# A change to a kernel

A Trainium2 kernel in raw Bass. Each change is traced through the code before it is run; then its result is given, and at the end why.

## The inputs

From the reference program:

~~~python
D_MODEL = 1024
BATCH = 1
SEQ = 512
DEPTH = 1
N_MEM = 256
MIX_WIDTH = D_MODEL
DA_WIDTH = MIX_WIDTH // 2
CV_WIDTH = MIX_WIDTH - DA_WIDTH
DA_HEADS = 4
DA_VDIM = DA_WIDTH // DA_HEADS
DA_QKDIM = DA_VDIM // 2
ROT_DIM = DA_QKDIM // 4
ROPE_THETA = 500000.0
Q_BLOCK = 128
CV_KERNEL = 31
X_HEADS = 4
X_HEAD_DIM = D_MODEL // X_HEADS
D_FF = 2816
FFN_KERNEL = 3
EPS = 1e-6
Q_COLS = DA_HEADS * 2 * DA_QKDIM
K_COLS = DA_HEADS * 2 * DA_QKDIM
V_COLS = DA_HEADS * DA_VDIM
CV_COLS = 2 * CV_WIDTH
IN_COLS = Q_COLS + K_COLS + V_COLS + CV_COLS
SB_HEADS = 8
SB_HEAD_DIM = 128
SB_WIDTH = SB_HEADS * SB_HEAD_DIM
SB_BLOCK = 128
GDN_HEADS = 8
GDN_HEAD_DIM = 128
GDN_WIDTH = GDN_HEADS * GDN_HEAD_DIM
GDN_CONV = 4
GDN_CHUNK = 64
PEER_HEADS = 8
PEER_N_KEYS = 128
PEER_N_EXPERTS = PEER_N_KEYS * PEER_N_KEYS
PEER_D_KEY = 256
PEER_HALF = PEER_D_KEY // 2
PEER_TOPK = 16
PEER_TOKEN_BLOCK = 128
IN_WIDTH = 3 * SB_WIDTH + 3 * GDN_WIDTH + GDN_WIDTH + 2 * GDN_HEADS + 2 * D_MODEL
def setup_inputs(seed=0):
    out = dict(first_inputs(seed))
    for name, value in second_inputs(seed + 1).items():
        if name != "x":
            out[name + "_2"] = value
    return out
def setup_inputs(seed=0):
    import zlib
    import numpy as np
    out = dict(_drawn_inputs(seed))
    spreads = {}
    factors = {'subln_g': 3.09,
     'cv_ln_g': 3.518,
     'cv_ln_b': 3.933,
     'norm_cross_g': 8.0,
     'norm_mem_g': 7.666,
     'norm_ffn_g': 2.794,
     'mix_norm_w_2': 2.962,
     'sb_q_norm_w_2': 25.807,
     'sb_k_norm_w_2': 25.842,
     'gdn_out_norm_w_2': 15.914,
     'ffn_norm_w_2': 26.24}
    for name, (base, spread) in spreads.items():
        noise = np.random.default_rng([zlib.crc32(name.encode()), seed]).standard_normal(out[name].shape)
        drawn = base * np.exp(spread * noise) if base else spread * noise
        out[name] = __import__('jax').numpy.asarray(drawn.astype(out[name].dtype))
    for name, factor in factors.items():
        out[name] = (out[name] * factor).astype(out[name].dtype)
    return out
~~~

## The kernel

This version passes the check below. Parts that the changes do not touch are left out, as marked.

~~~python
import math
from contextlib import ExitStack
import numpy as np
import concourse.bass as bass
from concourse import mybir
P = 128
F32 = mybir.dt.float32
F32R = mybir.dt.float32r
U32 = mybir.dt.uint32
I32 = mybir.dt.int32
ALU = mybir.AluOpType
ACT = mybir.ActivationFunctionType
AX = mybir.AxisListType.X
D = 1024
S = 512
KB = D // P
TB = S // P
NMEM = 256
MB = NMEM // P
EPS = 1e-6
TAPS = 31
FFB = 2816 // P
NH2 = 8
GROUPS = 16
EARLY = 12
BESIDE = (1, 1, 1, 2, 2, 2, 2, 5)
LATE = GROUPS - EARLY
TG = S // 32
NEG = -1e30
CONSTS = {}
# ... lines 31 to 35 left out
N_CONST = _at
PARAMS = {}
# ... lines 38 to 44 left out
N_PARAM = _at
TILE = {}
# ... lines 47 to 52 left out
N_TILES = _at
# ... lines 54 to 56 left out
    def put(name, a):
        o, n = CONSTS[name]
        c[:, o:o + n] = a
# ... lines 60 to 86 left out
    def __init__(self, eng, sem):
        self.eng, self.sem, self.n = eng, sem, 0
    def __call__(self, ins):
        ins.then_inc(self.sem, 1)
        self.n = self.n + 1
        self.eng.wait_ge(self.sem, self.n)
class Side:
    def __init__(self, eng, sems, barrier_name, others):
        self.eng, self.sems = eng, sems
        self.n = {}
        self.phase, self.me, self.others = 0, barrier_name, others
    def wait(self, name, k=1):
        self.n[name] = self.n.get(name, 0) + k
        self.eng.wait_ge(self.sems(name), self.n[name])
    def at(self, name, value):
        if value > 0:
            self.eng.wait_ge(self.sems(name), value)
    def made(self, name):
        k = self.n.get("made " + name, 0)
        self.n["made " + name] = k + 1
        return k
    def prime(self, name, k=1):
        self.eng.drain().then_inc(self.sems(name), k)
    def arrive(self):
        self.phase += 1
        self.eng.drain().then_inc(self.sems(self.me), 1)
    def meet(self):
        self.arrive()
        for o in self.others:
            self.eng.wait_ge(self.sems(o), self.phase)
def build(nc, a, first=True, second=True):
    with ExitStack() as ctx:
        sem_of = {}
        def sems(name):
            if name not in sem_of:
                sem_of[name] = ctx.enter_context(nc.semaphore(name))
            return sem_of[name]
        def sb(name, shape, dt=F32, on=None):
            return (on or ctx).enter_context(nc.sbuf_tensor("sb_" + name, shape, dt))
        ps = [ctx.enter_context(nc.psum_tensor(f"bank{i}", [P, 512], F32)) for i in range(8)]
# ... lines 127 to 138 left out
        def C(name, i=0, n=None):
            o, w = CONSTS[name]
            return cst[:, o + i:o + i + (n or w)]
        def PM(name, i=0, n=1):
            return par[:, PARAMS[name][0] + i:PARAMS[name][0] + i + n]
# ... lines 144 to 146 left out
        def over(spec, inner=()):
            with ExitStack() as e:
                got = {n: sb(n, s, d, on=e) for n, s, d in spec}
                for more in inner:
                    got.update(more())
            return got
        B = {}
# ... lines 154 to 162 left out
        B.update(over([("merged", [P, 8, S], F32)], (
# ... lines 164 to 167 left out
            lambda: over([("gq", [P, 8, S], F32)], (
# ... lines 169 to 172 left out
                lambda: over([("goH", [P, 8, S], F32R), ("goL", [P, 8, S], F32R), ("gg", [P, 8, S], F32)]))))))
        B.update(over([("slots", [P, 3, S], F32)], (
            lambda: over([("qp", [P, 16, S], F32), ("keys", [P, 16, P], F32), ("work", [P, 256], F32),
                          ("cand", [P, 256], F32), ("v12", [P, 2, 16], F32), ("i12", [P, 8, 2, 16], U32),
                          ("cv", [P, 8, 16], F32), ("ci", [P, 8, 16], U32), ("cc", [P, 2, 8, 16], U32),
                          ("cf", [P, 2, 8, 16], F32), ("if12", [P, 8, 2, 16], F32), ("eq", [P, 2048], F32),
                          ("eg", [P, 4, P], F32)]),
            lambda: over([("onehot", [P, 4, 4, P], F32), ("gated", [P, 4, 4, P], F32),
                          ("stage", [P, 2, P, 32], F32)]))))
# ... lines 182 to 186 left out
        W = a["weights"]
        Wl = W[0:n_loop].rearrange("(j s) p f -> j s p f", s=4)
        ident, ones = C("ident"), C("ones")
        def freed(t):
            past = min(max(t - TILE["down"], 0), 22)
            return t // 2 - past // 2
        def tile_ready(E, t, j=None, per=0):
            E.eng.wait_ge(sems(f"tile_done{t % 2}"), t // 2 + 1 if j is None else t // 2 + 1 + per * j)
        def emptied(E, t, j=None, per=0):
            v = freed(t) + 1
            E.eng.wait_ge(sems(f"bank_free{t % 2}"), v if j is None else v + per * j)
        def empties(ins, t):
            ins.then_inc(sems(f"bank_free{t % 2}"), 1)
        def bank(t, w=S):
            return ps[t % 2][:, 0:w]
        def square(E, x, w=S):
            i = E.made("sq")
            E.at("sq_used", i - 3)
            nc.scalar.activation(sq[:, i % 4, 0:w], x, ACT.Square).then_inc(sems("sq_ready"), 1)
        def norm_act(E, groups, nk, src, nt=TB, split=False, squared=False, when=None, **_):
            w = nt * P
            for g in range(0 if squared else groups):
                for k in range(nk):
                    if when:
                        when(k)
                    square(E, src(g, k), w)
            root_act(E, groups * nt)
            if split:
                for g in range(groups):
                    for k in range(nk):
                        hi_part(E, split(g, k)[0], w)
        def root_act(E, m):
            E.wait("var_ready")
            nc.scalar.activation(st[:, 1, 0:m], st[:, 0, 0:m], ACT.Sqrt).then_inc(sems("std_ready"), 1)
        def sum_block(E, first, g=0, nt=TB):
            if first:
                E.at("var_ready", E.made("norm"))
            E.wait("sq_ready")
            i = E.made("sq")
            for t in range(nt):
                o = g * nt + t
                mm = nc.tensor.matmul(ps[2][:, o:o + 1], sq[:, i % 4, t * P:(t + 1) * P], ones[:, 0:1],
                                      start=(first and t == 0), stop=True, skip_group_check=True)
            mm.then_inc(sems("sq_used"), 1)
        def norm_pe(E, groups, nk, src, nt=TB, summed=False, **_):
            w = nt * P
            for g in range(0 if summed else groups):
                for k in range(nk):
                    sum_block(E, g == 0 and k == 0, g, nt)
            for g in range(groups):
                spread_pe(E, w)
        def spread_pe(E, w=S):
            i = E.made("rb")
            E.wait("diag_ready")
            E.at("rb_used", i - 1)
            nc.tensor.matmul(ps[3 + i % 2][:, 0:w], ones, dg[:, i % 2, 0:w],
                             start=True, stop=True).then_inc(sems("rb_ready"), 1)
        def norm_dve(E, chain, groups, nk, src, gain, scale, nt=TB, split=None, dst=None, each="lo_ready"):
            w = nt * P
            root_dve(E, chain, groups, nk, scale, nt)
            diagonal(E, 0, nt)
            held = []
            for g in range(groups):
                if g + 1 < groups:
                    diagonal(E, g + 1, nt)
                spread_out(E, g, nk, src, gain, w, split, dst, each, held)
        def root_dve(E, chain, groups, nk, scale, nt=TB):
            m = groups * nt
            v = nc.vector
            E.wait("sq_used", groups * nk)
            v.tensor_scalar(st[:, 0, 0:m], ps[2][:, 0:m], scale, EPS, ALU.mult, ALU.add).then_inc(sems("var_ready"), 1)
            E.wait("std_ready")
            chain(v.reciprocal(st[:, 2, 0:m], st[:, 1, 0:m]))
            chain(v.tensor_tensor(st[:, 3, 0:m], st[:, 2, 0:m], st[:, 2, 0:m], ALU.mult))
            chain(v.tensor_tensor(st[:, 3, 0:m], st[:, 3, 0:m], st[:, 0, 0:m], ALU.mult))
            chain(v.tensor_scalar(st[:, 3, 0:m], st[:, 3, 0:m], -0.5, 1.5, ALU.mult, ALU.add))
            chain(v.tensor_tensor(st[:, 4, 0:m], st[:, 2, 0:m], st[:, 3, 0:m], ALU.mult))
        def diagonal(E, g, nt=TB):
            i = E.made("diag")
            E.at("rb_ready", i - 1)
            nc.vector.tensor_tensor(dg[:, i % 2, 0:nt * P].rearrange("p (a b) -> p a b", b=P),
                                    ident.unsqueeze(1).to_broadcast([P, nt, P]),
                                    st[:, 4, g * nt:(g + 1) * nt].unsqueeze(2).to_broadcast([P, nt, P]),
                                    ALU.mult).then_inc(sems("diag_ready"), 1)
# ... lines 271 to 295 left out
        def norm_beside_pe(E, b, k):
            for n in (2 * (b % 4), 2 * (b % 4) + 1) if k == 6 else ():
                if b < 4:
                    sum_block(E, n == 0, n)
                else:
                    spread_pe(E)
        def norm_beside_act(E, b, src):
            for g in (2 * b, 2 * b + 1) if b < 4 else ():
                square(E, src(g, 0))
        def norm_beside_dve(E, chain, b, groups, nk, src, gain, scale, dst):
            if b == 4:
                root_dve(E, chain, groups, nk, scale)
                diagonal(E, 0)
            for g in (2 * b - 8, 2 * b - 7) if b >= 4 else ():
                if g + 1 < groups:
                    diagonal(E, g + 1)
                spread_out(E, g, nk, src, gain, S, None, dst, None, None)
        def hi_part(E, H, w=S):
            E.wait("v_ready")
            i = E.made("v")
            nc.scalar.activation(H, tmp[:, i % 4, 0:w], ACT.Copy).then_inc(sems("hi_ready"), 1)
        def lo_part(E, what, w=S, name="lo_ready"):
            i, (H, L) = what
            E.wait("hi_ready")
            nc.vector.tensor_tensor(L, tmp[:, i % 4, 0:w], H.bitcast(F32), ALU.subtract).then_inc(sems(name), 1)
        HS = lambda g, k: (hH[:, k, :], hL[:, k, :])
        X = lambda g, k: xT[:, k, :]
        def main_norm(name):
            return dict(groups=1, nk=KB, src=X, gain=lambda g, k: PM(name, k), scale=1.0 / D, split=HS, each="h_ready")
        def beside(name, gain, scale):
            at = lambda g, k: B[name][:, g, :]
            return dict(groups=8, nk=1, src=at, dst=at, gain=gain, scale=scale)
        NORMS = {
# ... lines 329 to 351 left out
        G = [{}, {}]
# ... lines 353 to 357 left out
        LEVELS = 7
        X_BANK, Y_BANK = (6, 4), (7, 5)
        col = lambda x: slice(x * P, (x + 1) * P)
        def second_pe(E, products, products_and_sums, parts_ready, one_tile, turn, h_hi, h_lo):
# ... lines 362 to 365 left out
            def tiles_beside_norm(name, at=0, after=None):
                for b in range(8):
                    one_tile(TILE[name] + at + b, h_hi, h_lo, ready=lambda k: norm_beside_pe(E, b, k))
                    if after and b:
                        after(b - 1)
                if after:
                    after(7)
            def turn_values(b):
                emptied(E, TILE["sb_qkv"] + 16 + b)
                E.at("sbv_turned", b - 1)
                for t in range(TB):
                    mm = turn(ps[5 + b % 2][:, t * P:(t + 1) * P], B["sbv"][:, b, t * P:(t + 1) * P])
                mm.then_inc(sems("sbv_turn"), 1)
            tiles_beside_norm("sb_qkv", 8)
# ... lines 380 to 383 left out
            def sb_scores(h, kb):
                E.at("sb_L", TB * h - kb)
                E.at("sb_ls", TB * h - kb)
                nc.tensor.matmul(ps[4 + kb][:, 0:qw[kb]], B["sbk"][:, h, kb * P:(kb + 1) * P],
                                 B["sbq"][:, h, kb * P:S], start=True, stop=True).then_inc(sems("sb_z"), 1)
            def sb_sums(h, kb):
                E.at("sb_L", TB * h + TB - kb)
                E.at("sb_la", TB * h - kb)
                if kb == TB - 1:
                    E.at("sb_o_copied", h - 1)
                mm = nc.tensor.matmul(ps[kb][:, 0:qw[kb]], C("low"), B["Lp"][:, offs[kb]:offs[kb] + qw[kb]],
                                      start=True, stop=True)
                for later in range(kb + 1, TB):
                    mm = nc.tensor.matmul(ps[kb][:, P * (later - kb):qw[kb]], ones,
                                          B["Lp"][:, offs[later]:offs[later] + qw[later]],
                                          start=False, stop=True, skip_group_check=True)
                mm.then_inc(sems("sb_S"), 1)
# ... lines 401 to 424 left out
            for t in range(TB):
                mm = turn(ps[5][:, t * P:(t + 1) * P], tmp[:, 0, t * P:(t + 1) * P])
            mm.then_inc(sems("ba_turned"), 1)
            products("gdn_qkv", 8, h_hi, h_lo)
# ... lines 429 to 433 left out
            E.meet()
            for tb in range(TB):
                ts = slice(tb * P, (tb + 1) * P)
                E.at("gd_end", 2 * tb)
                for c in range(2):
                    g = G[c]
                    E.at("gd_setup", 2 * tb + c)
                    for x in range(4):
                        turn(ps[0][:, col(x)], B["gk"][:, 4 * c + x, ts])
                    for x in range(4):
                        mm = turn(ps[1][:, col(x)], B["gv"][:, 4 * c + x, ts])
                    mm.then_inc(sems("gd_turned"), 1)
                    for y in range(2):
# ... lines 447 to 452 left out
                    mm.then_inc(sems("gd_kk"), 1)
                for lv in range(LEVELS):
                    for c in range(2):
                        g = G[c]
                        E.wait("gd_N")
                        if lv == 0 and c == 1:
                            E.at("gd_setup", 2 * tb + 2)
                        if lv:
                            E.wait("gd_T")
                            E.at("gd_R", 14 * tb + 2 * (lv - 1) + c + 1)
                        for x in range(4):
                            mm = pe.matmul(ps[X_BANK[c]][:, col(x)], g["N"][:, x], g["T"][:, x] if lv else ident,
                                           start=True, stop=True)
                        mm.then_inc(sems("gd_X"), 1)
                    for c in range(2 if lv else 0):
                        g = G[c]
                        E.wait("gd_Xc")
                        if lv < LEVELS - 1:
                            for x in range(4):
                                mm = pe.matmul(ps[Y_BANK[c]][:, col(x)], g["R"][:, x], g["X"][:, x], start=True, stop=True)
                            mm.then_inc(sems("gd_Y"), 1)
                        for x in range(4):
                            mm = pe.matmul(ps[X_BANK[c]][:, col(x)], g["X"][:, x], g["R"][:, x], start=True, stop=True)
                        mm.then_inc(sems("gd_YT"), 1)
                for c in range(2):
                    for x in range(4):
                        mm = pe.matmul(ps[c][:, col(x)], B["gk"][:, 4 * c + x, ts], B["state"][:, 4 * c + x], start=True, stop=True)
                    mm.then_inc(sems("gd_kS"), 1)
                for c in range(2):
                    g = G[c]
                    E.wait("gd_rhs")
                    for x in range(4):
                        mm = pe.matmul(ps[2 + c][:, col(x)], g["R"][:, x], g["N"][:, x], start=True, stop=True)
                    mm.then_inc(sems("gd_v"), 1)
                for c in range(2):
                    g = G[c]
                    E.wait("gd_vc")
                    for x in range(4):
                        pe.matmul(ps[4 + c][:, col(x)], B["state"][:, 4 * c + x], g["er"][:, x], start=True, stop=False)
                        mm = pe.matmul(ps[4 + c][:, col(x)], g["X"][:, x], g["aT"][:, x], start=False, stop=True)
                    mm.then_inc(sems("gd_o"), 1)
                    for x in range(4):
                        mm = pe.matmul(ps[6 + c][:, col(x)], g["kw"][:, x], g["X"][:, x], start=True, stop=True)
                    mm.then_inc(sems("gd_S"), 1)
            E.arrive()
            tiles_beside_norm("z")
            products("gate_gdn", 8, h_hi, h_lo)
            E.at("gz_done", 8)
            products("branch_gdn", 8, lambda k: B["goH"][:, k, :], lambda k: B["goL"][:, k, :])
            E.arrive()
            products_and_sums("out2", ready=lambda k: E.wait("merged_parts"))
            norm_pe(E, summed=True, **NORMS["ffn2"])
            E.arrive()
            products("wq", 16, h_hi, h_lo, ready=parts_ready)
            E.meet()
            t0 = TILE["peer"]
            pe.wait_ge(sems("keys_in"), 16)
            def key_scores(u):
                tb, h = u // 8, u % 8
                E.at("tk_read", 2 * (u - 1))
                for c in range(2):
                    mm = pe.matmul(ps[2 + u % 2][:, c * P:(c + 1) * P], B["qp"][:, 2 * h + c, tb * P:(tb + 1) * P],
                                   B["keys"][:, 2 * h + c, :], start=True, stop=True)
                mm.then_inc(sems("tk_scores"), 1)
            def turn_slots(tb):
                for c in range(3):
                    E.wait("tk_expert")
                    E.at("slots_copied", 3 * tb + c)
                    turn(ps[4][:, 0:P], B["eg"][:, c]).then_inc(sems("slots_turned"), 1)
            n = 0
            key_scores(0)
            for u in range(32):
                if u + 1 < 32:
                    key_scores(u + 1)
                for _ in range(BESIDE[u % 8]):
                    one_tile(t0 + n, h_hi, h_lo)
                    n += 1
                if u % 8 == 0 and u:
                    turn_slots(u // 8 - 1)
            turn_slots(3)
            E.meet()
            E.prime("gb_product")
            with pe.Fori(0, TG) as j:
                for r in range(8):
                    pe.wait_ge(sems("gb_rows"), 8 * j + (r + 1))
                    pe.wait_ge(sems("gb_copied"), 8 * j + max(r - 2, 1))
                    for x in range(4):
                        mm = pe.matmul(ps[2 + r % 4][:, x * P:(x + 1) * P], B["gated"][:, r % 4, x], B["onehot"][:, r % 4, x],
                                       start=True, stop=True)
                    mm.then_inc(sems("gb_product"), 1)
                    if r % 4 == 3:
                        one_tile(t0 + n + r // 4, h_hi, h_lo, S, j, 2)
            E.arrive()
            def v_tile(t, z, before, j, step, per_turn):
                def weighed(k):
                    if before is not None:
                        m = before + k + 2
                        pe.wait_ge(sems("pz_ready"), m + per_turn * j)
                one_tile(t, lambda k: B["pzH"][:, z, k, :], lambda k: B["pzL"][:, z, k, :], S, j, step, ready=weighed)
            t0 += 8 * EARLY
            with pe.Fori(0, LATE) as j:
                for e in range(8):
                    one_tile(t0 + e, h_hi, h_lo, S, j, 16)
                for d in range(8):
                    v_tile(t0 + 8 + d, 0, 0 if d == 0 else None, j, 16, 8)
            t0 += 16 * LATE
            with pe.Fori(0, EARLY // 2) as j:
                for i in range(2):
                    for d in range(8):
                        v_tile(t0 + 8 * i + d, 1 - i, 8 * (LATE + i) if d == 0 else None, j, 16, 16)
            E.meet()
        def second_act(E, eng, copy_tiles, squares_behind):
            if not first:
                eng.wait_ge(sems("x_in"), 16)
            def normed(k):
                if first and k < KB - 1:
                    E.wait("x_normed")
                elif first:
                    E.at("rb_used", 1 + 1 + 4 + 1 + 1 + 1 + 1)
            norm_act(E, when=normed, **NORMS["mix2"])
            E.meet()
            copy_tiles("sb_qkv", 8, lambda b: B["sbq"][:, b, :])
            for at, name, norm in ((8, "sbk", "sb_q"), (16, "sbv", "sb_k")):
                emptied(E, TILE["sb_qkv"] + at - 2)
                emptied(E, TILE["sb_qkv"] + at - 1)
                for b in range(8):
                    norm_beside_act(E, b, NORMS[norm]["src"])
                    copy_tiles("sb_qkv", 1, lambda _: B[name][:, b, :], at=at + b)
                    if b == 3:
                        root_act(E, 8 * TB)
            E.meet()
            for h in range(NH2 + 2):
                if h < NH2:
                    t_all = sb_t[h % 2]
# ... lines 587 to 594 left out
                if h >= 2:
                    E.wait("sb_o")
                    act.activation(B["sbq"][:, h - 2, :], ps[3][:, :], ACT.Copy).then_inc(sems("sb_o_copied"), 1)
                if 1 <= h <= NH2:
                    for kb in reversed(range(TB)):
# ... lines 600 to 604 left out
            for h in range(NH2):
                act.activation(B["oH"][:, h, :], B["sbq"][:, h, :], ACT.Copy).then_inc(sems("hi_ready"), 1)
            E.meet()
            copy_tiles("gate_sb", 8, lambda b: B["merged"][:, b, :], func=ACT.Sigmoid)
# ... lines 609 to 619 left out
            for i in range(25):
# ... lines 621 to 625 left out
                if 8 <= i < 24:
                    if i % 8 < 4:
                        E.at("g_silu", i // 8 * 8 - 8 + 2 * (i % 8) + 2)
                    norm_beside_act(E, i % 8, NORMS["l2_q" if i < 16 else "l2_k"]["src"])
                if i < 24:
                    t = TILE["gdn_qkv"] + i
                    tile_ready(E, t)
                    E.at("gconv", i - 3)
                    empties(act.activation(B["gpad"][:, i % 4, 3:S + 3], bank(t), ACT.Copy), t)
                if 8 <= i < 24 and i % 8 == 3:
                    root_act(E, 8 * TB)
                if 1 <= i <= 24:
                    E.at("gconv", i)
                    to = B[("gq", "gk", "gv")[(i - 1) // 8]][:, (i - 1) % 8, :]
                    act.activation(to, to, ACT.Silu).then_inc(sems("g_silu"), 1)
            E.meet()
            bank4 = lambda m: ps[m][:, :].rearrange("p (x t) -> p x t", x=4)
            for tb in range(TB):
                for c in range(2):
                    g = G[c]
                    E.at("gd_rows", 2 * (2 * tb + c) + 1)
                    E.at("gd_end", 2 * tb)
                    act.activation(g["er"], bank4(4), ACT.Exp).then_inc(sems("gd_er"), 1)
                    E.wait("gd_dT")
                    act.activation(g["X"], g["X"], ACT.Exp).then_inc(sems("gd_dTe"), 1)
                for lv in range(1, LEVELS):
                    for c in range(2):
                        E.at("gd_X", 14 * tb + 2 * lv + c + 1)
                        act.activation(G[c]["X"], bank4(X_BANK[c]), ACT.Copy).then_inc(sems("gd_Xc"), 1)
                for c in range(2):
                    E.wait("gd_v")
                    act.activation(G[c]["X"], bank4(2 + c), ACT.Copy).then_inc(sems("gd_vc"), 1)
            E.meet()
            for b in range(9):
                if b < 8:
                    norm_beside_act(E, b, NORMS["gdn"]["src"])
                    copy_tiles("z", 1, lambda _: B["gg"][:, b, :], at=b, func=ACT.Silu)
                if b == 3:
                    root_act(E, 8 * TB)
                for g in (2 * b - 10, 2 * b - 9) if b >= 5 else ():
                    E.at("gz", g + 1)
                    act.activation(B["goH"][:, g, :], B["gq"][:, g, :], ACT.Copy).then_inc(sems("hi_ready"), 1)
            copy_tiles("gate_gdn", 8, lambda b: B["gg"][:, b, :], func=ACT.Sigmoid)
            for b in range(8):
                E.wait("merged")
                act.activation(hH[:, b, :], B["merged"][:, b, :], ACT.Copy).then_inc(sems("hi_ready"), 1)
            E.meet()
            squares_behind("out2")
            norm_act(E, squared=True, **NORMS["ffn2"])
            eng.dma_start(B["keys"][:], a["keys"].rearrange("n d k -> d n k")).then_inc(sems("keys_in"), 16)
            E.meet()
            copy_tiles("wq", 16, lambda b: B["qp"][:, b, :])
            E.meet()
            t0 = TILE["peer"]
            def early_gelu(n, slot, used, at, j=None, per=0):
                t = t0 + n
                tile_ready(E, t, j, per)
                if j is not None or used:
                    eng.wait_ge(sems(f"spilled{slot}"), 16 * used if j is None else 16 * used + 16 * j)
                act.activation(sq[:, slot, :], bank(t), ACT.Gelu).then_inc(sems(f"bank_free{t % 2}"), 1)
                emptied(E, t, j, per)
                eng.dma_start(at, sq[:, slot, :]).then_inc(sems(f"spilled{slot}"), 16)
            def keep_slots(tb):
                for c in range(3):
                    E.wait("slots_turned")
                    act.activation(B["slots"][:, c, tb * P:(tb + 1) * P], ps[4][:, 0:P], ACT.Copy).then_inc(sems("slots_copied"), 1)
            n = 0
            for u in range(32):
                for _ in range(BESIDE[u % 8]):
                    early_gelu(n, n % 4, n // 4, acts[n])
                    n += 1
                if u % 8 == 0 and u:
                    keep_slots(u // 8 - 1)
                if u % 8 == 7:
                    E.wait("tk_centred")
                    act.activation(B["cv"][:], B["cv"][:], ACT.Exp).then_inc(sems("tk_exp"), 1)
            keep_slots(3)
            E.meet()
            E.prime("gb_copied")
            for jj in range(2):
                E.prime(f"stage_out{jj}", 16)
            acts4 = acts.rearrange("(a b) p t -> a b p t", b=4)
            with eng.Fori(0, TG // 2) as j:
                for jj in range(2):
                    for r in range(8):
                        eng.wait_ge(sems("gb_product"), 16 * j + (8 * jj + r + 2))
                        if r == 0:
                            eng.wait_ge(sems(f"stage_out{jj}"), 16 * j + 16)
                        ins = act.activation(B["stage"][:, jj, :, 4 * r:4 * r + 4].rearrange("p e t -> p t e"),
                                             ps[2 + r % 4][:, :].rearrange("p (t e) -> p t e", t=4), ACT.Copy)
                        ins.then_inc(sems("gb_copied"), 1)
                        if r % 4 == 3:
                            b = 2 * jj + r // 4
                            early_gelu(n + b, b, n // 4, acts4[bass.ds(j + n // 4, 1), b].rearrange("o p t -> p (o t)"), j, 2)
                    eng.wait_ge(sems("gb_copied"), 16 * j + (8 * jj + 9))
                    eng.dma_start(gates.rearrange("(j s) p e t -> j s p (e t)", s=2)[bass.ds(j, 1), jj].rearrange("o p f -> p (o f)"),
                                  B["stage"][:, jj].rearrange("p e t -> p (e t)")).then_inc(sems(f"stage_out{jj}"), 16)
            for jj in range(2):
                eng.wait_ge(sems(f"stage_out{jj}"), 16 * (TG // 2) + 16)
            for b in range(4):
                eng.wait_ge(sems(f"spilled{b}"), 16 * 2 * EARLY)
            E.meet()
            t0 += 8 * EARLY
            by_group = gates.rearrange("g p (n e) t -> n p g (e t)", e=8)
            with eng.Fori(0, LATE) as j:
                eng.wait_ge(sems("pz_v"), 8 * j + 1)
                eng.dma_start(B["Gt"][:], by_group[bass.ds(j + EARLY, 1)].rearrange("o p g f -> p (o g) f")).then_inc(
                    sems("gates_in"), 16)
                for e in range(8):
                    t = t0 + e
                    tile_ready(E, t, j, 8)
                    n = 8 * j + e
                    if e >= 2:
                        eng.wait_ge(sems("pz_v"), n)
                    act.activation(sq[:, e % 2, :], bank(t), ACT.Gelu).then_inc(sems(f"bank_free{t % 2}"), 1)
                    if e >= 1:
                        eng.wait_ge(sems("pz_v"), n + 1)
                        act.activation(B["pzH"][:, 0, e - 1, :], tmp[:, (e - 1) % 4, :], ACT.Copy).then_inc(sems("pz_hi"), 1)
                eng.wait_ge(sems("pz_v"), 8 * j + 9)
                act.activation(B["pzH"][:, 0, 7, :], tmp[:, 3, :], ACT.Copy).then_inc(sems("pz_hi"), 1)
            gh = gates.rearrange("g p (n f e) t -> n f p g (e t)", f=2, e=4)
            ah = acts.rearrange("(n f e) p t -> n f p e t", f=2, e=4)
            def load_half(i, f, j=None):
                m = 8 * (LATE + i - 1) + 4 * f + 4 + 1
                eng.wait_ge(sems("pz_v"), m if j is None else m + 16 * j)
                gsrc = gh[i, f] if j is None else gh[bass.ds(2 * j + i, 1), f].rearrange("o p g x -> p (o g) x")
                asrc = ah[i, f] if j is None else ah[bass.ds(2 * j + i, 1), f].rearrange("o p e t -> p (o e) t")
                eng.dma_start(B["Gt"][:, :, 4 * f:4 * f + 4, :].rearrange("p g e t -> p g (e t)"), gsrc).then_inc(sems(f"half_in{f}"), 16)
                eng.dma_start(B["Ga"][:, 4 * f:4 * f + 4, :], asrc).then_inc(sems(f"half_in{f}"), 16)
            def early_hi(i, j=None, load=None):
                for e in range(8):
                    m = 8 * (LATE + i) + e + 2
                    eng.wait_ge(sems("pz_v"), m if j is None else m + 16 * j)
                    act.activation(B["pzH"][:, (i + 1) % 2, e, :], tmp[:, e % 4, :], ACT.Copy).then_inc(sems("pz_hi"), 1)
                    if load is not None and e % 4 == 3:
                        load_half(load, e // 4, j)
# ... lines 762 to 769 left out
        def second_dve(E, eng, chain, add_tiles):
# ... lines 771 to 856 left out
            wide = lambda ap: ap.unsqueeze(1).to_broadcast(bc)
            for tb in range(TB):
                ts = slice(tb * P, (tb + 1) * P)
                gs = lambda m, c: B["ga"][:, m, tb, 4 * c:4 * c + 4].unsqueeze(2).to_broadcast(bc)
                def next_level(c, lv):
                    g = G[c]
                    v.tensor_tensor(g["N"], g["LT"], wide(C("levels", lv * P, P)), ALU.mult).then_inc(sems("gd_N"), 1)
                for c in range(2):
                    g = G[c]
                    h = slice(4 * c, 4 * c + 4)
                    E.at("gd_rows", 2 * (2 * tb + c))
                    v.tensor_tensor(d4(0), wide(C("upi")), gs(1, c), ALU.mult).then_inc(sems("gd_diag"), 1)
                    v.tensor_tensor(d4(1), wide(ident), gs(0, c), ALU.mult).then_inc(sems("gd_diag"), 1)
# ... lines 870 to 881 left out
                    chain(v.tensor_tensor(g["aT"], g["aT"], wide(C("upi")), ALU.mult))
                    E.at("gd_rows", 2 * (2 * tb + c) + 2)
                    v.tensor_tensor(g["LT"], g["LT"], bank4(5), ALU.mult).then_inc(sems("gd_setup"), 1)
                    E.wait("gd_setup")
                    next_level(c, 0)
                for lv in range(LEVELS):
                    for c in range(2):
                        g = G[c]
                        E.at("gd_X", 14 * tb + 2 * lv + c + 1)
                        if lv == 0:
                            v.tensor_tensor(g["T"], wide(ident), bank4(X_BANK[c]), ALU.subtract).then_inc(sems("gd_T"), 1)
                            v.tensor_tensor(g["R"], wide(ident), g["N"], ALU.subtract).then_inc(sems("gd_R"), 1)
                            E.at("gd_R", 14 * tb + c + 1)
                        if lv < LEVELS - 1:
                            next_level(c, lv + 1)
# ... lines 897 to 917 left out
            def gated_lo(g):
                E.wait("hi_ready")
                v.tensor_tensor(B["goL"][:, g, :], B["gq"][:, g, :], B["goH"][:, g, :].bitcast(F32), ALU.subtract).then_inc(sems("gz_done"), 1)
# ... lines 921 to 931 left out
            def merged_lo(b):
                E.wait("hi_ready")
                v.tensor_tensor(hL[:, b, :], B["merged"][:, b, :], hH[:, b, :].bitcast(F32), ALU.subtract).then_inc(sems("merged_parts"), 1)
# ... lines 935 to 950 left out
            for u in range(32):
                tb, h = u // 8, u % 8
                E.wait("tk_scores")
                for c in range(2):
# ... lines 955 to 978 left out
                eq = B["eq"][:].rearrange("p (n i) -> p n i", i=16)
                E.at("slots_turned", 3 * tb)
                for c in range(2):
                    E.at("tk_expert", 3 * tb + c)
                    chain(v.tensor_tensor(eq, B["cf"][:, c].rearrange("p h s -> p (h s)").unsqueeze(2).to_broadcast([P, P, 16]),
                                          C("iota", 0, 16).unsqueeze(1).to_broadcast([P, P, 16]), ALU.is_equal))
                    e4 = B["eq"][:].rearrange("p (h s i) -> p h s i", h=8, i=16)
                    chain(v.tensor_tensor(e4, e4, B["if12"][:, :, c].unsqueeze(2).to_broadcast([P, 8, 16, 16]), ALU.mult))
                    v.tensor_reduce(B["eg"][:, c], eq, AX, ALU.add).then_inc(sems("tk_expert"), 1)
                cvs = B["cv"][:]
                chain(v.tensor_copy(B["eg"][:, 3, 0:8], B["cv"][:, :, 0]))
                v.tensor_tensor(cvs, cvs, B["eg"][:, 3, 0:8].unsqueeze(2).to_broadcast([P, 8, 16]), ALU.subtract).then_inc(sems("tk_centred"), 1)
                E.wait("tk_exp")
                chain(v.tensor_reduce(B["eg"][:, 3, 8:16], cvs, AX, ALU.add))
                chain(v.reciprocal(B["eg"][:, 3, 16:24], B["eg"][:, 3, 8:16]))
                v.tensor_tensor(B["eg"][:, 2].rearrange("p (h s) -> p h s", h=8), cvs,
                                         B["eg"][:, 3, 16:24].unsqueeze(2).to_broadcast([P, 8, 16]), ALU.mult).then_inc(sems("tk_expert"), 1)
            E.meet()
            with eng.Fori(0, TG) as j:
                e1 = B["slots"][:, 0].rearrange("p (j r x) -> p j r x", j=TG, x=4)
                for r in range(8):
                    eng.wait_ge(sems("gb_product"), 8 * j + max(r - 2, 1))
                    v.tensor_tensor(B["onehot"][:, r % 4], C("iota").unsqueeze(1).to_broadcast(bc),
                                    e1[:, bass.ds(j, 1), r].rearrange("p o x -> p (o x)").unsqueeze(2).to_broadcast(bc), ALU.is_equal)
                    for x in range(4):
                        at = lambda c: B["slots"][:, c].rearrange("p (j n) -> p j n", j=TG)[:, bass.ds(j, 1), 4 * r + x]
                        ins = v.tensor_scalar(B["gated"][:, r % 4, x], C("iota"), at(1), at(2), ALU.is_equal, ALU.mult)
                    ins.then_inc(sems("gb_rows"), 1)
# ... lines 1007 to 1059 left out
        ENGINES = ("pe", "act", "dve")
        def side(eng, me):
            return Side(eng, sems, f"{me}_idle", [f"{o}_idle" for o in ENGINES if o != me])
# ... lines 1063 to 1083 left out
            def split_tile(s, t, landed, used, done):
                pool.wait_ge(sems(f"raw_in{s}"), landed)
                if t is None or t >= 2:
                    pool.wait_ge(sems(f"tile_done{s % 2}"), used)
                nc.gpsimd.tensor_tensor(cell[:, 0:1], cell[:, 1:2], cell[:, 1:2], ALU.add)
                nc.gpsimd.tensor_scalar(wH[:, s % 2, :], raw[:, s, :], 1.0, 0.0, ALU.mult, ALU.add).then_inc(
                    sems("weights_hi"), 1)
                pool.wait_ge(sems("weights_hi"), done)
                nc.gpsimd.tensor_tensor(wL[:, s % 2, :], raw[:, s, :], wH[:, s % 2, :].bitcast(F32),
                                        ALU.subtract).then_inc(sems("weights_split"), 1)
# ... lines 1094 to 1101 left out
        def _(pe):
            E = side(pe, "pe")
            def three(out, w, H, L, k, w_slot, start, stop):
                c = slice(P * k, P * k + P)
                pe.matmul(out, wH[:, w_slot, c], H, start=start, stop=False)
                pe.matmul(out, wH[:, w_slot, c], L, start=False, stop=False)
                return pe.matmul(out, wL[:, w_slot, c], H, start=False, stop=stop)
            def one_tile(t, H, L, w=S, j=None, step=0, ready=None):
                def plus(n, per):
                    return n if j is None else n + per * j
                pe.wait_ge(sems("weights_split"), plus(t + 1, step))
                if t >= 2 or j is not None:
                    pe.wait_ge(sems(f"bank_free{t % 2}"), plus(freed(t), step // 2))
                for k in range(8):
                    if ready:
                        ready(k)
                    mm = three(bank(t, w), w, H(k), L(k), k, t % 2, k == 0, k == 7)
                mm.then_inc(sems(f"tile_done{t % 2}"), 1)
            def parts_ready(k):
                if k < KB - 1:
                    E.wait("h_ready")
                else:
                    E.at("rb_used", E.n["made rb"])
# ... lines 1125 to 1137 left out
            def products_and_sums(name, ready=None):
                for b in range(KB + 2):
                    if b < KB:
                        one_tile(TILE[name] + b, h_hi, h_lo, ready=None if b else ready)
                    if b >= 2:
                        sum_block(E, b == 2)
            def turn(out, in_):
                return nc.tensor.transpose(out, in_, ident)
            h_hi = lambda k: hH[:, k, :]
            h_lo = lambda k: hL[:, k, :]
            pe.wait_ge(sems("consts_in"), 32)
            if first:
# ... lines 1150 to 1152 left out
                for b in range(8):
# ... lines 1154 to 1158 left out
                    for m in range(MB):
                        mm = turn(ps[5 + b % 2][:, m * P:(m + 1) * P], B["vmT"][:, b % 4, m * P:(m + 1) * P])
                    mm.then_inc(sems("mem_turn"), 1)
                norm_pe(E, summed=True, **NORMS["mix"])
# ... lines 1163 to 1165 left out
                def exchange(b):
                    emptied(E, TILE["in_qkv"] + b)
                    E.at("roped", b - 1)
                    nc.tensor.matmul(ps[3 + b % 2][:, :], C("swap"), B["qkT"][:, b, :], start=True,
                                     stop=True).then_inc(sems("swapped"), 1)
# ... lines 1171 to 1173 left out
                for b in range(4):
                    emptied(E, TILE["in_qkv"] + 8 + b)
                    E.at("v_copied", b - 1)
                    for t in range(TB):
                        mm = turn(ps[5 + b % 2][:, t * P:(t + 1) * P], B["vT"][:, b, t * P:(t + 1) * P])
                    mm.then_inc(sems("v_turned"), 1)
                E.meet()
                units = [(h, i) for h in range(4) for i in range(TB)]
                def scores(u):
                    h, i = units[u]
                    E.at("probs", 2 * (u - 2))
                    for c in range(2):
                        r = slice(64 * c, 64 * c + 64)
                        nc.tensor.matmul(ps[2 * (u % 3) + c][:, 0:P * (i + 1)],
                                                  B["qkT"][r, h, i * P:(i + 1) * P],
                                                  B["qkT"][r, 4 + h, 0:P * (i + 1)], start=True, stop=True).then_inc(sems("scores"), 1)
                scores(0)
                scores(1)
                for u in range(len(units) + 1):
                    if u + 2 < len(units):
                        scores(u + 2)
                    if u < len(units):
                        E.wait("att")
                        E.at("attT", u)
                        for kb in range(units[u][1] + 1):
                            mm = turn(ps[6][:, kb * P:(kb + 1) * P], B["att"][:, u % 2, kb * P:(kb + 1) * P])
                        mm.then_inc(sems("att_turned"), 1)
                    if u >= 1:
# ... lines 1202 to 1217 left out
                def mixed(k):
                    if k < 4:
                        E.at("rb_used", spread - 3 + k)
                    else:
                        E.wait("conv_parts")
# ... lines 1223 to 1226 left out
                for u in range(17):
# ... lines 1228 to 1237 left out
                    if u >= 1:
# ... lines 1239 to 1242 left out
                        for m in range(MB):
                            mm = turn(ps[4 + w % 2][:, m * P:(m + 1) * P], B["px"][:, w % 2, m * P:(m + 1) * P])
                        mm.then_inc(sems("att_turned"), 1)
                        if i == TB - 1:
# ... lines 1247 to 1277 left out
            if second:
                second_pe(E, products, products_and_sums, parts_ready, one_tile, turn, h_hi, h_lo)
            else:
                E.meet()
        @block.scalar
        def _(eng):
            E = side(eng, "act")
            eng.wait_ge(sems("consts_in"), 32)
            def copy_tiles(name, n, to, w=S, at=0, func=ACT.Copy):
                for b in range(n):
                    t = TILE[name] + at + b
                    tile_ready(E, t)
                    empties(act.activation(to(b), bank(t, w), func), t)
            def squares_behind(name):
                for b in range(KB):
                    emptied(E, TILE[name] + b)
                    square(E, xT[:, b, :])
            if first:
# ... lines 1296 to 1301 left out
                for b in range(8):
# ... lines 1303 to 1306 left out
                    tile_ready(E, t)
                    empties(act.activation(B["vmT"][:, b % 4, :], bank(t, NMEM), ACT.Copy), t)
                norm_act(E, squared=True, **NORMS["mix"])
                E.meet()
# ... lines 1311 to 1320 left out
                for b in range(4):
                    E.wait("v_turned")
                    act.activation(B["vtok"][:, :, b * P:(b + 1) * P],
                                            ps[5 + b % 2][:, :].rearrange("p (t d) -> p t d", t=TB), ACT.Copy).then_inc(sems("v_copied"), 1)
                E.meet()
                units = [(h, i) for h in range(4) for i in range(TB)]
                def probabilities(u):
                    w = P * (units[u][1] + 1)
                    E.at("att", u - 1)
                    for c in range(2):
                        E.wait("row_max")
                        act.activation(B["p"][:, u % 2, c, 0:w], ps[2 * (u % 3) + c][:, 0:w], ACT.Exp,
                                                bias=ss[:, u % 2, 2 + c:3 + c], scale=0.125,
                                                accum_out=ss[:, u % 2, 4 + c:5 + c]).then_inc(sems("probs"), 1)
                probabilities(0)
                for u, (h, i) in enumerate(units):
# ... lines 1337 to 1339 left out
                    E.at("pv", u - 1)
                    act.activation(B["attT"][:, u % 2, 0:P * (i + 1)], ps[6][:, 0:P * (i + 1)], ACT.Copy).then_inc(sems("attT"), 1)
                    if u and i == 0:
                        E.at("pv", u)
                        act.activation(B["oT"][:, h - 1, :], ps[7][:, :], ACT.Copy).then_inc(sems("oT"), 1)
                E.at("pv", len(units))
                act.activation(B["oT"][:, 3, :], ps[7][:, :], ACT.Copy).then_inc(sems("oT"), 1)
                E.meet()
                norm_act(E, **NORMS["heads"])
# ... lines 1349 to 1354 left out
                for k in range(4):
                    E.at("silu", k + 1)
                    act.activation(hH[:, 4 + k, :], B["cacc"][:, k, :], ACT.Copy).then_inc(sems("hi_ready"), 1)
                E.meet()
                squares_behind("out")
# ... lines 1360 to 1362 left out
                for u in range(17):
# ... lines 1364 to 1369 left out
                    if u >= 1:
# ... lines 1371 to 1374 left out
                        act.activation(B["pxT"][:, h % 2, :, i * P:(i + 1) * P],
                                                ps[4 + w % 2][:, 0:NMEM].rearrange("p (m t) -> p m t", m=MB),
                                                ACT.Copy).then_inc(sems("attT"), 1)
                        if i == TB - 1:
                            for b in range(2):
                                E.wait("xo")
                                act.activation(hH[:, 2 * h + b, :], ps[6 + b][:, :], ACT.Copy).then_inc(sems("xo_hi"), 1)
                E.meet()
                squares_behind("co")
                norm_act(E, squared=True, **NORMS["ffn"])
                E.meet()
                for i in range(FFB + 2):
                    if i < FFB:
                        for c in range(2):
                            t = TILE["up"] + 2 * i + c
                            tile_ready(E, t)
                            E.at("ffn_conv", 2 * (i - 2) + c + 1)
                            empties(act.activation(B["uab"][:, i % 2, c, 2:S + 2], bank(t), ACT.Copy), t)
                    if 1 <= i <= FFB:
                        E.at("ffn_conv", 2 * (i - 1) + 2)
# ... lines 1395 to 1410 left out
        def _(eng):
            E = side(eng, "dve")
            chain = Chain(eng, sems("dve_step"))
            eng.wait_ge(sems("consts_in"), 32)
            def add_tiles(name, n=8):
                for b in range(n):
                    t = TILE[name] + b
                    tile_ready(E, t)
                    empties(v.tensor_tensor(xT[:, b, :], xT[:, b, :], bank(t), ALU.add), t)
            if first:
# ... lines 1421 to 1470 left out
                BEFORE, BEHIND = 72, 4 * TAPS - 3 * len(units)
# ... lines 1472 to 1480 left out
                def maxima(u):
                    i = units[u][1]
                    for c in range(2):
                        b = ps[2 * (u % 3) + c]
                        E.wait("scores")
                        chain(v.tensor_tensor(b[:, i * P:(i + 1) * P], b[:, i * P:(i + 1) * P], C("causal"), ALU.add))
                        chain(v.tensor_reduce(ss[:, u % 2, c:c + 1], b[:, 0:P * (i + 1)], AX, ALU.max))
                        v.tensor_scalar(ss[:, u % 2, 2 + c:3 + c], ss[:, u % 2, c:c + 1], -0.125, None, ALU.mult).then_inc(sems("row_max"), 1)
# ... lines 1489 to 1578 left out
def pack(w):
    k, m = w.shape
    return w.reshape(k // P, P, m // P, P).transpose(2, 1, 0, 3).reshape(m // P, P, k)
def columns(v, n):
    return np.asarray(v).reshape(n, P).T
def first_weights(i):
    w_in, ckv, up, down = i["w_in"][0], i["w_ckv"][0], i["w_up"][0], i["w_down"][0]
    u = pack(w_in[:, 1536:])
    ups = pack(up)
    pairs = lambda t, n: np.stack([t[:n], t[n:]], 1).reshape(2 * n, P, D)
    downs = down.reshape(FFB, P, 8, P).transpose(2, 0, 1, 3).reshape(22, 8, P, P).transpose(0, 2, 1, 3).reshape(22, P, D)
    return [pack(ckv), pairs(u, 4), pack(w_in[:, :1536]), pack(i["w_out"][0]), pack(i["w_cq"][0]),
            pack(i["w_co"][0]), pairs(ups, FFB), downs]
def parameters(i):
    one = lambda v, n: columns(v, n)
    taps = lambda w, n: np.asarray(w).reshape(w.shape[0], n, P).transpose(2, 1, 0).reshape(P, -1)
    rows = lambda v: np.broadcast_to(np.asarray(v).reshape(1, -1), (P, np.asarray(v).size))
    got = [one(i["norm_mix_g"], 8), one(i["norm_cross_g"], 8), one(i["norm_mem_g"], 8), one(i["norm_ffn_g"], 8),
           one(i["norm_final_g"], 8), one(i["mix_norm_w_2"], 8), one(i["ffn_norm_w_2"], 8), one(i["subln_g"], 1),
           taps(i["cv_dw_w"][0], 4), one(i["cv_dw_b"], 4), one(i["cv_ln_g"], 4), one(i["cv_ln_b"], 4),
           taps(i["ffn_dw_w"][0], 44), one(i["sb_q_norm_w_2"], 1), one(i["sb_k_norm_w_2"], 1),
           taps(i["gdn_conv_w_2"][0], 24), one(i["gdn_out_norm_w_2"], 1),
           rows(i["lam_q1"]), rows(i["lam_k1"]), rows(i["lam_q2"]), rows(i["lam_k2"]),
           rows(i["gdn_a_log_2"]), rows(i["gdn_dt_bias_2"])]
    return np.concatenate(got, 1)
def second_weights(i):
    w = i["w_in_2"][0]
    ba = np.concatenate([w[:, 7168:7184], np.zeros((D, P - 16), w.dtype)], 1)
    u = i["peer_u_2"][0].reshape(GROUPS, 8, P, KB, P).transpose(0, 1, 4, 3, 2).reshape(GROUPS, 8, P, D)
    d = i["peer_v_2"][0].reshape(GROUPS, 8, P, KB, P).transpose(0, 3, 2, 1, 4).reshape(GROUPS, 8, P, D)
    peer = [u[:EARLY].reshape(-1, P, D), np.concatenate([u, d], 1)[EARLY:].reshape(-1, P, D), d[:EARLY].reshape(-1, P, D)]
    return [pack(w[:, :3072]), pack(w[:, 7184:8208]), pack(i["w_branch_sb_2"][0]), pack(ba), pack(w[:, 3072:6144]),
            pack(w[:, 6144:7168]), pack(w[:, 8208:9232]), pack(i["w_branch_gdn_2"][0]), pack(i["w_out_2"][0]),
            pack(i["peer_w_q_2"][0])] + peer
def laid_out(i):
    keys = np.stack([i["peer_keys1_2"][0], i["peer_keys2_2"][0]], 1)
    return {
        "weights": np.concatenate(first_weights(i) + second_weights(i)),
        "consts": constants(),
        "params": np.ascontiguousarray(parameters(i)),
        "xT": np.ascontiguousarray(i["x"][0].T),
        "memT": np.ascontiguousarray(i["mem"][0].T),
        "pos": np.ascontiguousarray(i["positions"][0]),
        "keys": np.ascontiguousarray(keys.transpose(0, 1, 3, 2).reshape(2 * NH2, P, P)),
    }
def kernel(**inputs):
# ... lines 1625 to 1628 left out
    a = {k: nc.dram_tensor(f"in_{k}", v.shape, mybir.dt.from_np(v.dtype), kind="ExternalInput").ap()
         for k, v in arrays.items()}
    a["out"] = nc.dram_tensor("out_xT", (D, S), F32, kind="ExternalOutput").ap()
    a["gates"] = nc.dram_tensor("gates", (TG, P, P, 32), F32, kind="Internal").ap()
    a["acts"] = nc.dram_tensor("acts", (8 * EARLY, P, S), F32, kind="Internal").ap()
# ... lines 1634 to 1637 left out
~~~

## The check

Each version is built for the chip and then run in the instruction-level simulator with its race detector on. The run must end, and the outputs must be finite and agree with the reference within bounds. A version can fail by a data race, a semaphore race, a deadlock, NaN or inf, wrong values, a read of memory that it has not written, or a refusal by the build. The simulator fills memory that was never written with NaN and refuses most reads of bytes that still belong to an earlier tile. The race detector takes semaphore waits and drains, with what follows from them, as order. Queue order serves between TensorE's matmuls and transposes, except in the row-tile case below; on another engine it does not order a compute instruction's write after an earlier compute instruction's read, whatever the distance. It also counts as data races, when nothing orders them, two engines on one PSUM bank and 32-partition quadrant, reads included; two matmuls from different row tiles of one tiling mode into one bank and quadrant; and two Pool instructions in which different Q7 cores both read or both write the same 16 partitions, the cores being counted from each operand's start partition. A wait on an engine's compute instruction covers its earlier compute instructions. Most reads of SBUF or PSUM bytes last written under another tensor's name are refused, padding included.

## Change 1, to the kernel above

~~~diff
--- before.py
+++ after.py
@@ -515,10 +515,10 @@
                                    B["keys"][:, 2 * h + c, :], start=True, stop=True)
                 mm.then_inc(sems("tk_scores"), 1)
             def turn_slots(tb):
+                E.at("slots_copied", 3 * tb)
                 for c in range(3):
                     E.wait("tk_expert")
-                    E.at("slots_copied", 3 * tb + c)
-                    turn(ps[4][:, 0:P], B["eg"][:, c]).then_inc(sems("slots_turned"), 1)
+                    turn(ps[4 + c][:, 0:P], B["eg"][:, c]).then_inc(sems("slots_turned"), 1)
             n = 0
             key_scores(0)
             for u in range(32):
@@ -688,7 +688,7 @@
             def keep_slots(tb):
                 for c in range(3):
                     E.wait("slots_turned")
-                    act.activation(B["slots"][:, c, tb * P:(tb + 1) * P], ps[4][:, 0:P], ACT.Copy).then_inc(sems("slots_copied"), 1)
+                    act.activation(B["slots"][:, c, tb * P:(tb + 1) * P], ps[4 + c][:, 0:P], ACT.Copy).then_inc(sems("slots_copied"), 1)
             n = 0
             for u in range(32):
                 for _ in range(BESIDE[u % 8]):
~~~

### Trace

1. The diff, hunk by hunk.
- Hunk 1, `turn_slots` on TensorE: the per-`c` wait `E.at("slots_copied", 3 * tb + c)` becomes one wait `E.at("slots_copied", 3 * tb)` before the loop; the transpose of `B["eg"][:, c]` goes to `ps[4 + c][:, 0:P]`, banks 4, 5, 6.
- Hunk 2, `keep_slots` on ScalarE: the copy into `B["slots"][:, c, ...]` reads `ps[4 + c][:, 0:P]`.

2. Are the operands legal? `ps` holds `range(8)` banks of `[P, 512]` F32, so indices 4 to 6 exist. A 128-column fp32 transpose fits one bank. No allocation is added.

3. Who else uses banks 5 and 6 in this phase? `one_tile` writes `bank(t)` = `ps[t % 2]`; `key_scores` writes `ps[2 + u % 2]`; `early_gelu` reads `bank(t)`. VectorE's reads after `E.wait("tk_scores")` (lines 955 to 978) are left out; the scores lie in banks 2 and 3. No printed line of the phase names banks 5 or 6 otherwise.

4. Are earlier users of banks 5 and 6 finished? The delta-rule block uses them (`X_BANK`, `Y_BANK`, `ps[4 + c]`, `ps[6 + c]`). TensorE passes `E.meet()` after `products("wq", ...)`, waiting on `act_idle` and `dve_idle` at its phase. Phase count after the meet before the `tb` loop: TensorE has arrive, arrive, arrive, meet; ScalarE has four meets, the last after `copy_tiles("wq", ...)`. ScalarE's drain therefore precedes the first transpose. VectorE's matching calls are left out, but `meet` waits for the same phase number, four drains past that block's start.

5. Read after write. For tb=0, the transposes raise `slots_turned` to 1, 2, 3; `E.wait("slots_turned")` in `keep_slots(0)` waits for 1, 2, 3, and reads banks 4, 5, 6 in that order. For tb=1 the values are 4, 5, 6; for tb=3, 10, 11, 12. The increment sits on the transpose itself, and each copy reads the same 128 columns under the same tensor name. No unwritten bytes are read.

6. Write after read, with the hoisted wait. tb=0: `at` with value 0 emits nothing, and step 4 covers it. tb=1: waits `slots_copied` >= 3, which is all three copies of tb=0, so banks 4, 5, 6 are free. tb=2: >= 6. tb=3: >= 9. Only ScalarE's copies increment this semaphore, one each, twelve in total, so every value names one instruction.

7. Can two engines meet on one bank within a `tb`? The Trainium skill ("PSUM — Partial Sum Buffer") states that two engines on the same bank and quadrant collide, while different banks run clean. ScalarE reading bank 4 can now overlap the transpose into bank 5, and reading 5 the transpose into 6. The banks differ each time; each is rewritten only after step 6's wait.

8. What else did the removed waits (`3 * tb + 1`, `3 * tb + 2`) order? They put the c=1 and c=2 transposes after ScalarE's copies of the same `tb`, and so passed ScalarE's progress to whoever waits on `slots_turned`. VectorE does: `E.at("slots_turned", 3 * tb)` before rewriting `B["eg"]`. What it needs there is the transposes' reads of `eg[:, 0:3]` for tb-1, still covered directly by values 3, 6, 9. Does VectorE need ScalarE's order? The shared buffer is `B["cv"]`, ordered by `tk_centred` and `tk_exp`. `B["slots"]` is read by VectorE only after `E.meet()`. In the other direction `E.wait("tk_expert")` is unchanged, 1 to 12.

9. Is any increment now unordered with a wait? TensorE may raise `slots_turned` from 1 to 3 while ScalarE waits for 1. All increments come from TensorE transposes in one queue, so value n always means transpose n; `tk_expert` already ran in this counting form. On `slots_copied`, waits of 3, 6, 9 have one producer, and no clear is printed.

10. Deadlock? The remaining wait has the value the old c=0 wait had, moved ahead of `E.wait("tk_expert")`; both had to pass before the first transpose anyway. `turn_slots(1)` at u=16 needs `keep_slots(0)` at u=8, which needs only `turn_slots(0)`. Two waits per `tb` vanish, so no cycle is added.

11. Later users. The gating loop writes `ps[2 + r % 4]`, banks 2 to 5. `turn_slots(3)` and `keep_slots(3)` are each followed by `E.meet()`, whose drain covers ScalarE's last reads of banks 4 to 6. Those matmuls have `start=True`, so the written-bits left by the transposes do not enter the sums.

12. Weighing. No fault was found. Values are unchanged, since each `slots[:, c]` still receives the transpose of `eg[:, c]`. The riskiest new access is the rewrite of bank 6 at tb+1 against ScalarE's c=2 read at tb, closed by `E.at("slots_copied", 3 * tb)`. The version should pass.

Verdict before the run: it passes the check (chance of passing: 94 in 100).

### Result

The version passed the check. It also gave the right result on a Trainium2 chip.

## Why change 1 passed

A near version failed with a data race:

~~~text
PsumBankConflict: PSUM bank conflict (core 0): Activation READ(bank4) and the earlier PE WRITE(bank4) both use PSUM bank 4, partitions 0-31, and nothing orders them: the earlier instruction is PE instruction #7917 and engine Activation is only synchronized with PE instructions through #7915.
Prior Instruction I-6998 :  PE Matmult wait:S[tk_expert]>=3 out=[dt.float32@bank4_set+256:[[512, 128], [1, 128]]] in=[dt.float32@sb_consts_set:[[1921, 128], [1, 128]], dt.float32@sb_eg_set+256:[[512, 128], [1, 128]]] start_tensor_calc=True stop_tensor_calc=True is_transpose=True tile_size=(128, 128) tile_position=(0, 0)  update:S[slots_turned]++1
[cut]
~~~

From that version to this one:

~~~diff
--- before.py
+++ after.py
@@ -519,5 +519,5 @@
                 for c in range(3):
                     E.wait("tk_expert")
-                    turn(ps[4][:, c * P:(c + 1) * P], B["eg"][:, c]).then_inc(sems("slots_turned"), 1)
+                    turn(ps[4 + c][:, 0:P], B["eg"][:, c]).then_inc(sems("slots_turned"), 1)
             n = 0
             key_scores(0)
@@ -689,5 +689,5 @@
                 for c in range(3):
                     E.wait("slots_turned")
-                    act.activation(B["slots"][:, c, tb * P:(tb + 1) * P], ps[4][:, c * P:(c + 1) * P], ACT.Copy).then_inc(sems("slots_copied"), 1)
+                    act.activation(B["slots"][:, c, tb * P:(tb + 1) * P], ps[4 + c][:, 0:P], ACT.Copy).then_inc(sems("slots_copied"), 1)
             n = 0
             for u in range(32):
~~~

Hoisting `E.at("slots_copied", 3 * tb)` out of the loop removes the only order between ScalarE's copy for one `c` and the later transposes of the same `tb`. It holds because `turn(ps[4 + c][:, 0:P], ...)` and the copy from `ps[4 + c][:, 0:P]` give each `c` its own bank. A bank is rewritten only at the next `tb`, after `slots_copied` reaches 3, 6 or 9.

The rule is in the Trainium skill, "PSUM — Partial Sum Buffer": two engines on one bank and quadrant collide even at disjoint columns, while different banks run clean. The message agrees with it.

The near version wrote `ps[4][:, c * P:(c + 1) * P]`, three column ranges of bank 4. The message names I-6998, waiting on `tk_expert>=3`, with output `bank4_set+256` and input `sb_eg_set+256`: the c=2 transpose of tb=0, 2 × 128 = 256. The Activation read is ordered only through PE #7915, two before #7917, so it is likely the c=0 copy of `keep_slots(0)`, which waits only for `slots_turned` >= 1. The original kernel also shared bank 4, protected by the per-`c` wait `3 * tb + c`. The chip run of the changed version gave the right result; the near version on a chip is not run.

The trace in hindsight. Step 7 decided it: overlapping read and transpose within one `tb` fall on different banks, the very point at which the near version failed. Step 6 closed reuse across `tb` with the values 3, 6, 9. Step 3 rested on left-out VectorE lines for its use of banks 5 and 6, and step 4 on VectorE's left-out barrier calls; the pass with the race detector on settles both for this run. It also settles step 9's doubt about counting increments on `slots_turned`.

To carry over. When a per-item wait between a TensorE write to PSUM and another engine's copy is hoisted out of the loop, check that the items now in flight together sit in different banks, not in different columns of one bank and quadrant. Then check that the hoisted wait's value covers every copy of the previous round.
